# A change to a kernel

A Trainium2 kernel in raw Bass. Each change is traced through the code before it is run; then its result is given, and at the end why.

## The inputs

From the reference program:

~~~python
D_MODEL = 1024
BATCH = 1
SEQ = 256
DEPTH = 2
CHUNK = 64
SB_BLOCK = 128
EPS = 1e-6
GLA_HEADS = 4
GLA_HEAD_K = 64
GLA_HEAD_V = 128
GLA_DK = GLA_HEADS * GLA_HEAD_K
GLA_DV = GLA_HEADS * GLA_HEAD_V
GLA_GATE_RANK = 16
GLA_GATE_NORMALIZER = 16.0
SB_HEADS = 8
SB_HEAD_DIM = 64
SB_D = SB_HEADS * SB_HEAD_DIM
MIX_WIDTH = GLA_DV + SB_D
IN_WIDTH = 2 * GLA_DK + 2 * GLA_DV + GLA_GATE_RANK + 3 * SB_D
CONV_WIDTH = 31
D_FF = -(-8 * D_MODEL // (3 * 256)) * 256
N_EVEN = (DEPTH + 1) // 2
N_ODD = DEPTH // 2
DEPTH_2 = 1
GRID_W = 64
CTX_LEN = 256
MLA_HEADS = 4
MLA_Q_LORA = 256
MLA_KV_LORA = 128
MLA_NOPE = 128
MLA_ROPE = 64
MLA_V = 128
MLA_WIDTH = MLA_HEADS * MLA_V
ROPE_BASE = 10000.0
ATTN_BLOCK = 128
HG_HEADS = 4
HG_K = 128
HG_V = 64
HG_WIDTH = HG_HEADS * HG_V
HG_CHUNK = 64
FN_GROUPS = 4
FN_GROUP_DIM = 64
FN_WIDTH = FN_GROUPS * FN_GROUP_DIM
MIX_WIDTH_2 = MLA_WIDTH + HG_WIDTH + FN_WIDTH
FFN_HIDDEN = -(-8 * D_MODEL // (3 * 256)) * 256
O_CQ = 0
def setup_inputs(seed=0):
    out = dict(first_inputs(seed))
    for name, value in second_inputs(seed + 1).items():
        if name != "x":
            out[name + "_2"] = value
    return out
def setup_inputs(seed=0):
    import zlib
    import numpy as np
    out = dict(_drawn_inputs(seed))
    spreads = {}
    factors = {'hy_sb_q_norm': 4.834,
     'hy_sb_k_norm': 5.265,
     'cv_b_pw1': 5.537,
     'cv_b_dw': 2.832,
     'cv_ln_b': 5.964,
     'cv_b_pw2': 3.645,
     'ctx_2': 3.852,
     'b_mod_2': 2.721,
     'norm1_g_2': 8.0,
     'norm2_g_2': 16.706,
     'q_norm_g_2': 8.0,
     'kv_norm_g_2': 8.0,
     'hg_norm_g_2': 8.0}
    for name, (base, spread) in spreads.items():
        noise = np.random.default_rng([zlib.crc32(name.encode()), seed]).standard_normal(out[name].shape)
        drawn = base * np.exp(spread * noise) if base else spread * noise
        out[name] = __import__('jax').numpy.asarray(drawn.astype(out[name].dtype))
    for name, factor in factors.items():
        out[name] = (out[name] * factor).astype(out[name].dtype)
    return out
~~~

## The kernel

This version passes the check below. Parts that the changes do not touch are left out, as marked.

~~~python
from contextlib import ExitStack
import numpy as np
P = 128
D, T, KT = 1024, 256, 8
FT = 22
BLK = 16
UNIT = BLK * P
SLOTS, RAW_SLOTS = 3, 2
CHUNK = 64
TAPS = 31
ON_DVE = 1
TAPS_BY = (0, 3, 6, 11, 16, 21, 26, 31)
EPS = 1e-6
N_IN1, N_OUT, N_PW1, N_IN2 = 12, 4, 8, 11
N_FFN = 33
# ... lines 16 to 19 left out
U_FFN = [U_OUT1 + N_OUT, 0, 0]
U_PW1 = U_FFN[0] + N_FFN
U_PW2 = U_PW1 + N_PW1
# ... lines 23 to 49 left out
def program(nc, A):
# ... lines 51 to 54 left out
    with ExitStack() as ctx:
        sems = {}
        def S(name):
            if name not in sems:
                sems[name] = ctx.enter_context(nc.semaphore(name))
            return sems[name]
        base = -(-nc.sbuf_base // 64) * 64
        def at(name, kib, cols, dt=F32, parts=P):
            return nc.alloc_sbuf_tensor_at(name, [parts, cols], dt, offset=base + int(kib * 1024))
        raw = at("raw", 0, RAW_SLOTS * UNIT)[:, :].rearrange("p (s n) -> p s n", s=RAW_SLOTS)
# ... lines 65 to 72 stand in the diff
        h_lo = at("h_lo", 124, 4 * T, F32R)[:, :].rearrange("p (j f t) -> p j f t", j=2, f=2)
        RSK = at("RSK", 136.875, 2)[:, :]
        SG = at("SG", 128, 2 * T)[:, :].rearrange("p (f t) -> p f t", f=2)
        HF = at("HF", 130, 2 * T)[:, :].rearrange("p (f t) -> p f t", f=2)
        XT = at("XT", 112, 2 * D)[:, :].rearrange("p (t d) -> p t d", t=2)
        SSQ = SG[:, 0, 0:4]
        RS = at("RS", 132, T)[:, :]
# ... lines 80 to 95 left out
        PS = ctx.enter_context(nc.psum_tensor("PS", [P, 8, 512], F32))[:, :, :]
# ... lines 97 to 123 left out
        U4 = [at(f"U4{r}", kib, 4 * PACKT)[:, :].rearrange("p (g t) -> p g t", g=4)
              for r, kib in enumerate((120, 124.5, 104, 190))]
        PADT = T + 32
        CU = at("CU", 156, KT * PADT)[:, :].rearrange("p (k t) -> p k t", k=KT)
        PWR = at("PWR", 177, 4 * T)[:, :].rearrange("p (f t) -> p f t", f=2)
        SIG = at("SIG", 166, 2 * T)[:, :].rearrange("p (f t) -> p f t", f=2)
        CTX = at("CTX", 168, KT * T)[:, :].rearrange("p (k t) -> p k t", k=KT)
# ... lines 131 to 136 stand in the diff
        QQ = at("QQ", 128, 1024)[:, :]
        KC = at("KC", 172, 1024)[:, :]
        XO = at("XO", 176, 6 * T)[:, :].rearrange("p (n t) -> p n t", n=6)
        CKV = at("CKV", 182, 1024)[:, :].rearrange("p (n t) -> p n t", n=2)
        HI = at("HI", 186, 1024)[:, :].rearrange("p (s t n) -> p (s t) n", s=2, t=2)
        mlw = at("mlw", 140, N_MLW)[:, :]
# ... lines 143 to 195 left out
        def split_hi(act, u, slot, rslot, n):
            act.wait_ge(S(f"raw_loaded{rslot}"), n * 16)
            if not (isinstance(u, int) and u < SLOTS):
                act.wait_ge(S("unit_done"), u - (SLOTS - 1))
            nc.scalar.activation(w_hi[:, slot, :], raw[:, rslot, :], ACT.Copy).then_inc(S("hi_done"), 1)
        def split_lo(dve, u, slot, rslot):
            dve.wait_ge(S("hi_done"), u + 1)
            dve.tensor_tensor(w_lo[:, slot, :], raw[:, rslot, :], w_hi[:, slot, :].bitcast(F32),
                              ALU.subtract).then_inc(S("lo_done"), 1)
        def hi(act, u):
            if u < UNITS:
                split_hi(act, u, u % SLOTS, u % RAW_SLOTS, u // RAW_SLOTS + 1)
        def lo(dve, u):
            if u < UNITS:
                split_lo(dve, u, u % SLOTS, u % RAW_SLOTS)
        def split_mm(out, H, L, xh, xl, start, stop, **kw):
            nc.tensor.matmul(out, H, xh, start=start, stop=False, **kw)
            nc.tensor.matmul(out, H, xl, start=False, stop=False, **kw)
            return nc.tensor.matmul(out, L, xh, start=False, stop=stop, **kw)
        def idle_products(bank, n):
            for _ in range(n):
                nc.tensor.matmul(PS[:, bank, :], zero[:, 0:P], zero, start=True, stop=True)
        def wblk(slot, b):
            return w_hi[:, slot, b * P:(b + 1) * P], w_lo[:, slot, b * P:(b + 1) * P]
        def feature_unit(slot, outs, src, wait_k=None, middle=None, mixed=False):
            for nb in range(2):
                if nb == 1 and middle is not None:
                    middle()
                for k in range(KT):
                    if nb == 0 and wait_k is not None:
                        wait_k(k)
# ... lines 227 to 232 stand in the diff
                if k == 2 and after_two is not None:
                    after_two()
                blocks = [wblk(slot, nb * KT + k) for nb in range(2)]
                wait_hi(k)
                for nb, (H, L) in enumerate(blocks):
                    nc.tensor.matmul(outs[nb], H, a_hi[:, k, src, :], start=k == 0 and not (one_bank and nb), stop=False,
                                     skip_group_check=True)
                    nc.tensor.matmul(outs[nb], L, a_hi[:, k, src, :], start=False, stop=False, skip_group_check=True)
                wait_lo(k)
                for nb, (H, L) in enumerate(blocks):
                    last = nc.tensor.matmul(outs[nb], H, a_lo[:, k, src, :], start=False, stop=k == KT - 1,
                                            skip_group_check=True)
            return last
        def token_unit(slot, outs, wait_k=None, middle=None):
            for n, (s, t, out) in enumerate(outs):
                if n == 1 and middle is not None:
                    middle()
                for k in range(KT):
                    if n == 0 and wait_k is not None:
                        wait_k(k)
                    wh, wl = (w[:, slot, k * 256:(k + 1) * 256] for w in (w_hi, w_lo))
                    xh, xl = (a[:, k, s, t * P:(t + 1) * P] for a in (a_hi, a_lo))
                    nc.tensor.matmul(out, xh, wh, start=k == 0, stop=False)
                    nc.tensor.matmul(out, xl, wh, start=False, stop=False)
                    last = nc.tensor.matmul(out, xh, wl, start=False, stop=k == KT - 1)
            return last
# ... lines 259 to 266 left out
        HALF = {0: 0, 1: 0, 2: 0, 3: 0}
# ... lines 268 to 277 left out
        def norm_factor(act, n, after):
# ... lines 279 to 281 left out
            else:
                rs, ss = RS, PS[:, NORM_ROW.get(n, 6), 0:T]
            nc.scalar.activation(rs, ss, ACT.Ln, scale=1.0 / D, bias=prm_eps).then_inc(S("norm_ln"), 1)
            act.wait_ge(S("norm_ln"), n + 1)
            nc.scalar.activation(rs, rs, ACT.Exp, scale=-0.5).then_inc(S("norm_rs"), 1)
            if after:
                table(after)
        def norm_act(act, n, shift=None, split=True, before=None, after=None, meanwhile=None, units=None,
# ... lines 290 to 307 left out
            for j in range(4):
                if shift is None:
                    act.wait_ge(S("norm_hn"), 8 * NORM_HN[n] + 2 * j + 2)
                    nc.scalar.activation(a_hi[:, 2 * j:2 * j + 2, 0, :], HN[:, 2 * j:2 * j + 2, :], ACT.Copy)\
                        .then_inc(S("norm_hi"), 1)
                else:
                    for k in (2 * j, 2 * j + 1):
                        act.wait_ge(S("norm_hn"), 8 * NORM_HN[n] + k + 1)
                        nc.scalar.activation(a_hi[:, k, 0, :], HN[:, k, :], ACT.Identity, bias=shift(k))\
# ... lines 317 to 338 left out
        def ctx_hi(act, j):
            for k in (2 * j, 2 * j + 1):
                act.wait_ge(S("ctx_hn"), k + 1)
                i = nc.scalar.activation(a_hi[:, k, 1, :], HN[:, k, :], ACT.Identity, bias=MOD[:, k, 1:2])
            i.then_inc(S("ctx_hi_done"), 1)
        def ctx_lo(dve, j):
            dve.wait_ge(S("ctx_hi_done"), j + 1)
            for k in (2 * j, 2 * j + 1):
                i = dve.scalar_tensor_tensor(a_lo[:, k, 1, :], HN[:, k, :], MOD[:, k, 1:2],
                                             a_hi[:, k, 1, :].bitcast(F32), ALU.add, ALU.subtract)
            i.then_inc(S("act_lo"), 1)
        def folded_act(act, n, before=None, after=None, units=None, last=None):
# ... lines 351 to 353 left out
            for j in range(4):
# ... lines 355 to 357 left out
                for k in (2 * j, 2 * j + 1):
                    i = nc.scalar.activation(a_hi[:, k, HALF[n], :], X[:, k, :], ACT.Copy, scale=g[:, k:k + 1])
# ... lines 360 to 362 left out
            if last is not None:
                hi(act, last)
# ... lines 365 to 382 left out
        def wait_bank(eng, f, b):
            if b == 3:
                eng.wait_ge(S("unit_done"), U_FFN[f] + N_FFN)
# ... lines 386 to 424 left out
        def token_sums(pe, n, banks):
            row = NORM_ROW.get(n, 6)
            for b in banks:
                t, e = b // 2, b % 2
                if b == 0:
                    pe.wait_ge(S("norm_rs"), n)
# ... lines 431 to 457 left out
        def fold_squares(dve, n):
            for i, w in enumerate((4, 2, 1) if n else (4, 2)):
                first = i == 0
                dve.wait_ge(*((S("norm_sq"), 4 * n + 4) if first else (S("sq_folded"), SQ_FOLDS.get(n - 1, 0) + i)))
                dve.tensor_tensor(SQ[:, 0:w, :], SQ[:, 0:w, :], SQ[:, w:2 * w, :], ALU.add).then_inc(S("sq_folded"), 1)
        def fold_pair(dve, n):
            dve.wait_ge(S("norm_sq"), 4 * n + 2)
            dve.tensor_tensor(SQ[:, 0:2, :], SQ[:, 0:2, :], SQ[:, 2:4, :], ALU.add).then_inc(S("sq_folded"), 1)
        def norm_pe(pe, n):
            if n:
                pe.wait_ge(S("norm_rs"), n)
            pe.wait_ge(S("sq_folded"), SQ_FOLDS[n])
            tiles = (0, 1) if n == 0 else (0, 1, 4, 5, 6, 7)
            for k in tiles:
                if k in (4, 6):
                    pe.wait_ge(S("norm_sq"), 4 * n + k // 2 + 1)
                i = nc.tensor.matmul(PS[:, 6, 0:T], ones, SQ[:, k, :], start=k == 0, stop=k == tiles[-1],
                                     skip_group_check=True)
            i.then_inc(S("norm_ss"), 1)
        def norm_tokens_pe(pe, n):
            pe.wait_ge(S("norm_rs"), n)
# ... lines 479 to 482 left out
        def norm_dve(dve, n, gain, shift):
            dve.wait_ge(S("norm_rs"), n + 1)
            if n == 4:
                wait_laid(dve, 1, 3)
            def low(k):
                dve.wait_ge(S("norm_hi"), NORM_HI[n] + k + 1)
                dve.scalar_tensor_tensor(a_lo[:, k, 0, :], HN[:, k, :], shift(k), a_hi[:, k, 0, :].bitcast(F32),
                                         ALU.add, ALU.subtract).then_inc(S("act_lo"), 1)
# ... lines 491 to 524 left out
        def out_units_pe(pe, u0, event, update, src=0, sums=None):
            for j in range(N_OUT):
# ... lines 527 to 531 left out
                if j == 0 and event == "cv":
                    feature_unit_by_input(u % SLOTS, outs, src, lambda k: pe.wait_ge(S("cv_hi"), k // 2 + 1),
                                          lambda k: wait_act(pe, event, k), True).then_inc(S("unit_done"), 1)
                    continue
                feature_unit(u % SLOTS, outs, src, (lambda k: wait_act(pe, event, k)) if j == 0 else None)\
                    .then_inc(S("unit_done"), 1)
            if sums:
                norm_pe(pe, sums)
        PAIRS = FT // 2
# ... lines 541 to 545 left out
        def ffn_pe(pe, f, event, norm=None):
            u0 = U_FFN[f]
            src = HALF[norm] if norm else 0
            turns = (PAIRS - 1) // 2
            def gate_up(u, slot, part, bank, j, first=False, middle=None):
# ... lines 551 to 553 left out
                for t in range(2):
# ... lines 555 to 558 left out
                    for e in range(4):
# ... lines 560 to 566 left out
                        i = nc.tensor.matmul(out, a_lo[:, k, src, ts], wh, start=False, stop=k == KT - 1,
                                             skip_group_check=True)
                    if part == 1 and t == 0:
                        i.then_inc(S("gu_half"), 1)
                i.then_inc(S("unit_done"), 1)
            def gate_up_by_input(u, slot, part, bank):
                pe.wait_ge(S("lo_done"), u + 1)
                for e in range(4):
# ... lines 575 to 582 left out
                    for t in range(2):
                        out, ts = PS[:, bank + t, :], slice(t * P, (t + 1) * P)
                        i = nc.tensor.matmul(out, a_lo[:, k, 0, ts], wh, start=False, stop=k == KT - 1,
                                             skip_group_check=True)
                        if k == KT - 1 and t == 0:
                            i.then_inc(S("gu_half"), 1)
                i.then_inc(S("unit_done"), 1)
# ... lines 590 to 596 left out
            def down_tokens(u, slot, j, par_, parts=(0, 1)):
# ... lines 598 to 604 left out
                if 1 in parts:
                    i.then_inc(S("unit_done"), 1)
# ... lines 607 to 621 left out
            def down_ends():
                j, slot = PAIRS - 1, (u0 + N_FFN - 1) % SLOTS
# ... lines 624 to 637 left out
                earlier(1, 1).then_inc(S("unit_done"), 1)
# ... lines 639 to 642 left out
                final(1, 1).then_inc(S("unit_done"), 1)
            def turn(i, o, last=False, first=False):
                for r in range(2):
                    u, slot = u0 + 2 + 6 * o + 3 * r, (u0 + 2 + 3 * r) % SLOTS
                    j, par_ = i * 2 + (1 + r + 2 * o), (1 + r) % 2
                    bank = 4 + 2 * par_
# ... lines 649 to 666 left out
            if norm:
                pe.wait_ge(S("norm_rs"), norm + 1)
# ... lines 669 to 683 left out
        def ffn_act(act, f, folded=False, between=None):
            u0 = U_FFN[f]
            turns = (PAIRS - 1) // 2
            def gates(u, bank, j):
                for t in range(2):
                    if t == 0:
                        act.wait_ge(S("gu_half"), j + (f * PAIRS + 1))
                    else:
                        act.wait_ge(S("unit_done"), u + 1)
# ... lines 693 to 701 left out
            def scaled_hi(i, w, j):
                act.wait_ge(S("raw_scaled"), j + 1)
                act.wait_ge(S("unit_done"), i * 6 + w - (SLOTS - 1))
                nc.scalar.activation(w_hi[:, w % SLOTS, :], raw[:, w % RAW_SLOTS, :], ACT.Copy).then_inc(S("hi_done"), 1)
            def turn(i, o, meanwhile=None, last=False):
                for r in range(2):
                    v = u0 + 2 + 6 * o + 3 * r
                    j, par_ = i * 2 + (1 + r + 2 * o), (1 + r) % 2
                    bank = 4 + 2 * par_
# ... lines 711 to 717 left out
                    if f == 2 and last and r == 1:
# ... lines 719 to 721 left out
                    gates(i * 6 + (v + 1), bank, j)
                    ahead(i, v + 4)
            if f == 0:
                act.wait_ge(S("norm_rs"), 2)
# ... lines 726 to 729 left out
            else:
                hi(act, u0 + 2)
                hi(act, u0 + 3)
                if folded:
                    act.wait_ge(S("norm_rs"), 2 * f + 2)
# ... lines 735 to 743 left out
            turn(0, turns - 1, last=True)
# ... lines 745 to 751 left out
        def mod_rows(dve, op):
# ... lines 753 to 758 left out
            dve.tensor_tensor_reduce(out=MODJ, in0=modraw[:, n % 2, :], in1=CROW[:, c, :], scale=1.0, scalar=0.0,
                                     op0=ALU.mult, op1=ALU.add, accum_out=MOD[:, n, c:c + 1]).then_inc(S("mod_done"), 1)
        def ffn_dve(dve, f, folded=False, between=None, mods=None):
            u0 = U_FFN[f]
            turns = (PAIRS - 1) // 2
            def products(bank, j):
                for t in range(2):
                    dve.wait_ge(S("silu_done"), (j + f * PAIRS) * 2 + (t + 1))
                    if folded:
                        dve.scalar_tensor_tensor(HF[:, t, :], PS[:, bank + t, T:2 * T], RSK[:, t:t + 1], SG[:, t, :],
                                                 ALU.mult, ALU.mult).then_inc(S("hf_done"), 1)
                    else:
                        dve.tensor_tensor(HF[:, t, :], SG[:, t, :], PS[:, bank + t, T:2 * T], ALU.mult)\
                            .then_inc(S("hf_done"), 1)
            def hidden_lo(bank, j, par_):
                dve.wait_ge(S("h_hi_done"), j + (f * PAIRS + 1))
                dve.tensor_tensor(h_lo[:, par_].rearrange("p f t -> p (f t)"), PS[:, bank, :],
                                  h_hi[:, par_].rearrange("p f t -> p (f t)").bitcast(F32), ALU.subtract)\
                    .then_inc(S("h_lo_done"), 1)
            def ahead(i, w):
                if not (isinstance(i, int) and i * 6 + w >= UNITS):
                    split_lo(dve, i * 6 + w, w % SLOTS, w % RAW_SLOTS)
# ... lines 781 to 783 left out
            def scaled(i, w):
                dve.wait_ge(S(f"raw_loaded{w % RAW_SLOTS}"), (i * 3 + (w // RAW_SLOTS + 1)) * 16)
                both = raw[:, w % RAW_SLOTS, :].rearrange("p (f d) -> p f d", f=2)
                dve.tensor_tensor(both, both, G2R.unsqueeze(1).to_broadcast([P, 2, D]), ALU.mult).then_inc(S("raw_scaled"), 1)
            def turn(i, o, meanwhile=None, last=False):
                for r in range(2):
                    v = u0 + 2 + 6 * o + 3 * r
                    j, par_ = i * 2 + (1 + r + 2 * o), (1 + r) % 2
                    bank = 4 + 2 * par_
# ... lines 793 to 796 left out
                    hidden_lo(bank ^ 2, j - 1, 1 - par_)
# ... lines 798 to 800 left out
                    if f == 2 and last and r == 1:
                        scaled(i, v + 3)
                    ahead(i, v + 3)
                    products(bank, j)
                    if f < 2 and last and r == 1:
                        hidden_lo(bank, j, par_)
# ... lines 807 to 829 left out
            turn(0, turns - 1, last=True)
# ... lines 831 to 848 left out
                    token_copy(dve.tensor_copy, b).then_inc(S("xt_copied"), 1)
                norm_dve(dve, 4, lambda k: GSC[:, 0, k:k + 1], lambda k: MOD[:, k, 0:1])
                lo(dve, u0 + N_FFN + 1)
        epsc = at("epsc", 207.1875, 2)[:, :]
        prm_eps = epsc[:, 0:1]
        QK_BANK = (6, 6, 4, 5)
# ... lines 855 to 860 stand in the diff
        def half(e):
            return slice(64 * e, 64 * e + 64)
        GLA_MM = {"ranks": 1, "factors": 2, "gate": 3, "keys": 4, "updates": 5, "outputs": 6, "sums": 7}
        GLA_MM = {"ranks": 1, "factors": 2, "gate": 3, "keys": 4, "updates": 5, "outputs": 6, "sums": 7}
        block = ctx.enter_context(nc.Block())
        @block.sync
        def _(sp):
# ... lines 868 to 882 left out
            for u in range(RAW_SLOTS, UNITS):
                if U_PW1 + 4 + ON_DVE <= u < U_PW1 + 4 + KT:
                    packed(u - U_PW1 - 4)
# ... lines 886 to 893 left out
        def _(pe):
# ... lines 895 to 905 left out
            def factor_columns():
                pe.wait_ge(S("norm_rs"), 1)
                for t in range(2):
                    i = nc.tensor.matmul(PS[:, 7, t:t + 1], RS[0:1, t * P:(t + 1) * P], ones[0:1, 0:1], start=True,
                                         stop=True)
                i.then_inc(S("gla_mm"), 1)
            def in1_by_input(u, middle=None):
                outs = [PS[:, 4 + u, t * T:(t + 1) * T] for t in range(2)]
                for k in range(KT):
# ... lines 915 to 925 left out
                    for t, out in enumerate(outs):
                        xh, xl = (a[:, k, 0, t * P:(t + 1) * P] for a in (a_hi, a_lo))
                        nc.tensor.matmul(out, xh, wh, start=k == 0 and t == 0, stop=False, skip_group_check=True)
                        nc.tensor.matmul(out, xl, wh, start=False, stop=False, skip_group_check=True)
                        last = nc.tensor.matmul(out, xh, wl, start=False, stop=k == KT - 1, skip_group_check=True)
                last.then_inc(S("unit_done"), 1)
            def in1(u, middle=None):
# ... lines 933 to 936 left out
                if u in (6, 7):
                    last = token_unit(u % SLOTS, [(0, t, outs[t]) for t in range(2)], None, middle)
                else:
                    last = feature_unit(u % SLOTS, outs, 0, middle=middle)
                last.then_inc(S("unit_done"), 1)
            def qk_ss(j):
                pe.wait_ge(S("qk_sq"), j + 1)
                if j == 0:
                    pe.wait_ge(S("norm_rs"), 1)
# ... lines 946 to 999 left out
            def sb_z(g):
# ... lines 1001 to 1009 left out
                for e in range(2):
                    r, b = half(e), SB_BANK[g] + e
                    kT, qT = QKN[r, g * T:(g + 1) * T], QKN[r, 1024 + g * T:1024 + (g + 1) * T]
                    nc.tensor.matmul(PS[:, b, 0:256], kT[:, 0:P], qT, start=True, stop=False, skip_group_check=True)
                    i = nc.tensor.matmul(PS[:, b, 256:384], kT[:, P:T], qT[:, P:T], start=False, stop=False,
                                         skip_group_check=True)
                i.then_inc(S("sb_z"), 1)
            def sb_between(g):
                pe.wait_ge(S("sb_keep"), g + 1)
                for e in range(2):
                    nc.tensor.matmul(PS[:, SB_BANK[g] + e, 0:384], minus, SBM[:, g % 2, e, :], start=False, stop=False,
                                     skip_group_check=True)
                    i = nc.tensor.matmul(PS[:, SB_BANK[g] + e, 128:256], minus_all, SBM[:, g % 2, e, 256:384],
                                         start=False, stop=True, skip_group_check=True)
# ... lines 1024 to 1035 left out
            def out1(j, ks, blocks=range(2)):
# ... lines 1037 to 1040 left out
                for nb in blocks:
                    for k in ks:
                        wait_act(pe, "o1", k)
                        H, L = wblk(u % SLOTS, nb * KT + k)
                        i = split_mm(PS[:, b, nb * T:(nb + 1) * T], H, L, a_hi[:, k, 1, :], a_lo[:, k, 1, :],
                                     k + nb == 0, k == KT - 1, skip_group_check=True)
                if KT - 1 in ks:
                    i.then_inc(S("unit_done"), 1)
# ... lines 1049 to 1082 left out
                                             U4[k % 4][:, g, 4 * q:4 * q + T], start=q == 0, stop=q == 7)
                i.then_inc(S("conv_done"), 1)
            for j in range(N_PW1):
                u = U_PW1 + j
                pe.wait_ge(S("lo_done"), u + 1)
                if j >= 2:
# ... lines 1089 to 1100 stand in the diff
                    conv(j - 2)
            conv(6)
            for k in range(ON_DVE, KT - 1):
                pe.wait_ge(S("cv_read"), k + 1 - ON_DVE)
                nc.tensor.matmul(PS[:, 6, 0:T], ones, HN[:, k, :], start=k == ON_DVE, stop=False)
            pe.wait_ge(S("cv_tap"), ON_DVE * (TAPS + 1))
# ... lines 1107 to 1124 left out
            CTX_AHEAD = (2, KT)
            def context_products(nb, ks):
                pe.wait_ge(S("lo_done"), U_IN2 + 1)
                for k in ks:
                    wait_act(pe, "ctx", k)
                    H, L = wblk(U_IN2 % SLOTS, nb * KT + k)
                    split_mm(PS[:, nb, T:2 * T], H, L, a_hi[:, k, 1, :], a_lo[:, k, 1, :], k == 0, k == KT - 1,
                             skip_group_check=True)
            def first_in2_unit():
                for k in range(KT):
                    wait_hi_tile(pe, 4, k)
                    for nb in range(2):
                        H, L = wblk(U_IN2 % SLOTS, nb * KT + k)
                        src, out = (0, PS[:, nb, 0:T]) if k < CTX_AHEAD[nb] else \
                            (slice(0, 2), PS[:, nb, :].rearrange("p (s t) -> p s t", s=2))
                        nc.tensor.matmul(out, H, a_hi[:, k, src, :], start=False, stop=False, skip_group_check=True)
                        nc.tensor.matmul(out, L, a_hi[:, k, src, :], start=False, stop=False, skip_group_check=True)
                    wait_lo_tile(pe, "mix2", k)
                    for nb in range(2):
                        H, L = wblk(U_IN2 % SLOTS, nb * KT + k)
                        src, out = (0, PS[:, nb, 0:T]) if k < CTX_AHEAD[nb] else \
                            (slice(0, 2), PS[:, nb, :].rearrange("p (s t) -> p s t", s=2))
                        i = nc.tensor.matmul(out, H, a_lo[:, k, src, :], start=False, stop=k == KT - 1,
                                             skip_group_check=True)
# ... lines 1149 to 1177 left out
            for j in range(N_IN2):
# ... lines 1179 to 1189 left out
                if j == 0 or 3 <= j <= 6:
                    outs = [PS[:, b + nb, :].rearrange("p (s t) -> p s t", s=2) for nb in range(2)]
                    if j == 0:
                        i = first_in2_unit()
                    else:
                        i = feature_unit(u % SLOTS, outs, slice(0, 2))
                elif j == 7:
                    for s in range(2):
                        i = token_unit(u % SLOTS, [(s, t, PS[:, b + s, t * T:(t + 1) * T]) for t in range(2)])
# ... lines 1199 to 1201 left out
                else:
                    i = feature_unit(u % SLOTS, [PS[:, b, nb * T:(nb + 1) * T] for nb in range(2)], 0)
                i.then_inc(S("unit_done"), 1)
# ... lines 1205 to 1220 left out
            def ml_queries(blocks, b):
                for n, nb in enumerate(blocks):
                    for k in range(2):
                        i = nc.tensor.matmul(PS[:, b + n // 2, (n % 2) * T:(n % 2 + 1) * T],
                                             uq[:, k, nb * P:(nb + 1) * P], CQN[:, k, :], start=k == 0, stop=k == 1)
# ... lines 1226 to 1397 left out
            for m in MIX_ORDER[1]:
                pe.wait_ge(S("act_lo"), ACT_LO["o2"] + MIX_ORDER[1].index(m) + 1)
                for nb in range(2):
                    for k in (2 * m, 2 * m + 1):
                        H, L = wblk(U_OUT2 % SLOTS, nb * KT + k)
                        i = split_mm(PS[:, 4, nb * T:(nb + 1) * T], H, L, o_hi[:, k, :], o_lo[k // 4][:, k % 4, :],
                                     m == MIX_ORDER[1][0] and k % 2 + nb == 0, m == MIX_ORDER[1][-1] and k % 2 == 1,
                                     skip_group_check=True)
            i.then_inc(S("unit_done"), 1)
            for j in range(1, N_OUT):
# ... lines 1408 to 1410 left out
                feature_unit((U_OUT2 + j) % SLOTS, [PS[:, 4 + j % 2, nb * T:(nb + 1) * T] for nb in range(2)], 0,
                             mixed=True)\
                    .then_inc(S("unit_done"), 1)
# ... lines 1414 to 1418 left out
        def _(act):
# ... lines 1420 to 1425 left out
            def first_tiles(j):
                wait_x(act, 0, j)
                for k in (2 * j, 2 * j + 1):
                    i = nc.scalar.activation(a_hi[:, k, 0, :], X[:, k, :], ACT.Copy, scale=g[:, k:k + 1])
# ... lines 1430 to 1457 left out
            def copy_proj(u):
                act.wait_ge(S("unit_done"), u + 1)
# ... lines 1460 to 1513 left out
            act.wait_ge(S("gla_mm"), GLA_MM["sums"])
# ... lines 1515 to 1554 left out
            mix_split_act(act, 0, mix1_ready, (3,))
            folded_act(act, 1, after=SILU, units=U_OUT1, last=U_FFN[0] + 2)
            ffn_act(act, 0, True)
            token_folded_act(act, 2, 0, SIGMOID, U_PW1 + 2)
            def conv_read(k):
                act.wait_ge(S("conv_done"), k + 1 - ON_DVE)
# ... lines 1561 to 1566 stand in the diff
                nc.scalar.activation(SIG[:, j % 2, :], PWR[:, j % 2, T:2 * T], ACT.Sigmoid,
                                     bias=prm("bpw1", 8 + j)).then_inc(S("sig_done"), 1)
                if j:
                    hi(act, U_PW1 + j + 2)
                if j == 1:
                    ctx_squares(act)
# ... lines 1573 to 1590 left out
            nc.scalar.activation(RS, RS, ACT.Ln, bias=prm_eps).then_inc(S("ln_a"), 1)
            act.wait_ge(S("ln_a"), 3)
            nc.scalar.activation(RS, RS, ACT.Exp, scale=-0.5).then_inc(S("ln_a"), 1)
            table(SILU)
            for j in range(4):
# ... lines 1596 to 1600 left out
                nc.scalar.activation(a_hi[:, 2 * j:2 * j + 2, 1, :], SQ[:, 2 * j:2 * j + 2, :], ACT.Copy)\
# ... lines 1602 to 1614 left out
            for j in range(N_IN2):
# ... lines 1616 to 1639 left out
                act.wait_ge(S("unit_done"), u + 1)
                if j == 0:
                    i = nc.scalar.activation(CKV, PS[:, 0:2, :], ACT.Copy)
                elif j < 3:
                    i = nc.scalar.activation(QQ[:, (j - 1) * 512:j * 512], PS[:, b, :], ACT.Sigmoid)
                elif j < 7:
# ... lines 1646 to 1650 left out
                elif j == 7:
# ... lines 1652 to 1798 left out
        def _(dve):
# ... lines 1800 to 1829 left out
            dve.wait_ge(S("norm_rs"), 1)
            dve.wait_ge(S("gla_mm"), GLA_MM["ranks"])
            dve.tensor_tensor(GLR, PS[0:16, 3, 0:T], RS[0:16, :], ALU.mult).then_inc(S("glr_done"), 1)
            def copy_proj(u):
                dve.wait_ge(S("unit_done"), u + 1)
# ... lines 1835 to 1850 left out
            for a in range(2):
                dve.tensor_scalar(LA[:, a * T:(a + 1) * T], PS[:, 3, a * T:(a + 1) * T], prm("bgate", a), 0.0,
                                  ALU.add, ALU.min).then_inc(S("gate_read"), 1)
# ... lines 1854 to 1858 left out
            dve.tensor_tensor_scan(CUM, RESET, LA, 0.0, ALU.mult, ALU.add).then_inc(S("gla_step"), 1)
            dve.wait_ge(S("gla_step"), 2)
            cum = CUM.rearrange("p (m c) -> p m c", c=CHUNK)
            dve.tensor_tensor(KEND.rearrange("p (m c) -> p m c", c=CHUNK),
                              cum[:, :, CHUNK - 1:CHUNK].to_broadcast([P, 8, CHUNK]), cum, ALU.subtract)\
# ... lines 1864 to 1872 left out
            for n in range(4):
                for a in range(2):
# ... lines 1875 to 1877 left out
                    else:
                        dve.wait_ge(S("state_done"), 2 * n + a - 1)
                        dve.scalar_tensor_tensor(ST[:, n, a, :], ST[:, n - 1, a, :], DEC[:, a * 4 + n:a * 4 + n + 1], U,
                                                 ALU.mult, ALU.add).then_inc(S("state_done"), 1)
# ... lines 1882 to 1903 left out
            md = sbmask.rearrange("p (b n) -> p b n", b=3)[:, 0:3:2, :].unsqueeze(1).to_broadcast([P, 2, 2, P])
            def sb_keep(g):
# ... lines 1906 to 1909 left out
                dve.scalar_tensor_tensor(m, z, 0.0, l, ALU.max, ALU.add).then_inc(S("sb_v"), 1)
# ... lines 1911 to 1913 left out
            def sb_logs(g):
# ... lines 1915 to 1917 left out
                dve.scalar_tensor_tensor(SBZ[:, g % 3], PS[:, SB_BANK[g]:SB_BANK[g] + 2, 0:384], 0.0,
                                         SBBIAS.rearrange("p b n -> p (b n)").unsqueeze(1).to_broadcast([P, 2, 384]),
                                         ALU.min, ALU.add).then_inc(S("sb_lz2"), 1)
# ... lines 1921 to 1945 left out
            def residual_units(u0, add, norm=None, sums=None):
                if u0 != U_OUT1:
                    lo(dve, u0 + 2)
                for j in range(N_OUT):
                    dve.wait_ge(S("unit_done"), u0 + j + 1)
                    add(j)
                    if norm and j:
                        folded_lo(dve, norm, j - 1)
                    if sums and j == 2:
                        fold_pair(dve, sums)
                    if j < 2 or j < 3 and not sums:
                        lo(dve, u0 + j + 3)
                if sums:
# ... lines 1959 to 1962 left out
            def plain(j):
                ks = slice(2 * j, 2 * j + 2)
                dve.tensor_tensor(X[:, ks, :], X[:, ks, :], PS[:, OUT1_BANK[j], :].rearrange("p (k t) -> p k t", k=2),
                                  ALU.add).then_inc(S("x_updated"), 1)
# ... lines 1967 to 1971 left out
            def taps_laid(k):
                if k >= ON_DVE + 2:
                    dve.wait_ge(S("conv_done"), k - 1 - ON_DVE)
                dve.tensor_tensor(W4[:, k % 2].rearrange("p g q m -> p (g q) m"),
                                  cst[:, CST["diag"][0]:CST["diag"][0] + 32].unsqueeze(1).to_broadcast([P, 32, 32]),
                                  prm("wdw", 32 * k, 32).unsqueeze(2).to_broadcast([P, 32, 32]), ALU.mult)\
                    .then_inc(S("w4_built"), 1)
            def scaled(k):
                dve.wait_ge(S("unit_done"), U_PW1 + k + 1)
                if k == 0:
# ... lines 1982 to 1987 stand in the diff
            def gate(k):
                dve.wait_ge(S("sig_done"), k + 1)
                dve.scalar_tensor_tensor(CU[:, k, TAPS - 1:TAPS - 1 + T], PWR[:, k % 2, 0:T], prm("bpw1", k),
                                         SIG[:, k % 2, :], ALU.add, ALU.mult).then_inc(S("cu_done"), 1)
            def tap(n):
                k, j = n // TAPS, n % TAPS
                sums = (HN[:, k, :], SQ[:, 6 + k, :])
                out, moved, w = sums[j % 2], CU[:, k, j:j + T], prm("wdw", 32 * k + j)
                if j >= 2:
                    dve.wait_ge(S("cv_tap"), k * (TAPS + 1) + j - 1)
                    i = dve.scalar_tensor_tensor(out, moved, w, out, ALU.mult, ALU.add)
                elif j == 1:
                    i = dve.tensor_scalar(out, moved, w, None, ALU.mult)
                else:
                    dve.wait_ge(S("cu_done"), k + 1)
                    i = dve.tensor_scalar(out, moved, w, prm("bdw", k), ALU.mult, ALU.add)
                i.then_inc(S("cv_tap"), 1)
                if j == TAPS - 1:
                    dve.wait_ge(S("cv_tap"), (k + 1) * (TAPS + 1) - 1)
                    dve.tensor_tensor(sums[0], sums[0], sums[1], ALU.add).then_inc(S("cv_tap"), 1)
            lo(dve, U_PW1 + 2)
            for k in range(KT):
# ... lines 2010 to 2013 left out
                if k:
                    lo(dve, U_PW1 + k + 2)
# ... lines 2016 to 2020 left out
            def without(ks):
                dve.tensor_tensor(HN[:, ks, :], HN[:, ks, :], MU.unsqueeze(1).to_broadcast([P, ks.stop - ks.start, T]),
# ... lines 2023 to 2031 left out
            dve.tensor_tensor(RS, MU, MU, ALU.mult).then_inc(S("ln_d"), 1)
# ... lines 2033 to 2037 left out
            dve.scalar_tensor_tensor(RS, PS[:, 6, T:2 * T], 1.0 / D, RS, ALU.mult, ALU.subtract).then_inc(S("ln_d"), 1)
# ... lines 2039 to 2042 left out
            for k in range(KT):
                dve.scalar_tensor_tensor(HN[:, k, :], HN[:, k, :], prm("lng", k), RS, ALU.mult, ALU.mult)\
                    .then_inc(S("ln_d"), 1)
            for j in range(4):
                ks = slice(2 * j, 2 * j + 2)
                dve.wait_ge(S("cv_hi"), j + 1)
                dve.tensor_tensor(a_lo[:, ks, 1, :], SQ[:, ks, :], a_hi[:, ks, 1, :].bitcast(F32), ALU.subtract)\
                    .then_inc(S("act_lo"), 1)
            def biased(j):
                for e in range(2):
                    k = 2 * j + e
                    i = dve.scalar_tensor_tensor(X[:, k, :], PS[:, 4 + j % 2, e * T:(e + 1) * T], prm("bpw2", k),
                                                 X[:, k, :], ALU.add, ALU.add)
# ... lines 2056 to 2058 left out
            dve.tensor_tensor(MOD[:, 0:16, :], MOD[:, 0:16, :], prm("bmod", 0, 16).unsqueeze(2).to_broadcast([P, 16, 2]),
                              ALU.add).then_inc(S("modv"), 1)
            dve.wait_ge(S("modv"), 1)
            for n, c in enumerate((0, 1)):
                dve.scalar_tensor_tensor(GSC[:, n, :], MOD[:, 8:16, c], 1.0, prm("n1g", 0, 8), ALU.add, ALU.mult)\
# ... lines 2064 to 2072 left out
            dve.tensor_tensor(MOD[:, 16:48, 0], MOD[:, 16:48, 0], prm("bmod", 16, 32), ALU.add).then_inc(S("modv"), 1)
            dve.wait_ge(S("modv"), 4)
            dve.scalar_tensor_tensor(GSC[:, 2, :], MOD[:, 32:40, 0], 1.0, prm("n2g", 0, 8), ALU.add, ALU.mult)\
# ... lines 2076 to 2087 left out
            def hg_context(d):
                for h in range(4):
# ... lines 2090 to 2092 left out
                    i = dve.tensor_tensor_scan(f, f, ones[:, 0:1].to_broadcast([P, T]), 1.0, ALU.mult, ALU.mult)
# ... lines 2094 to 2098 left out
            def hg_copy(g):
# ... lines 2100 to 2103 left out
                mask = c2("lmask")[:, mi * 64:(mi + 1) * 64].bitcast(I32).unsqueeze(1).to_broadcast([P, 8, 64])
# ... lines 2105 to 2150 left out
            def hg_states(d, steps):
# ... lines 2152 to 2158 left out
                for c in steps:
# ... lines 2160 to 2165 left out
                    dve.tensor_tensor(dst, dst, PS[:, b, col:col + T], ALU.add).then_inc(S("hg_state"), 1)
# ... lines 2167 to 2177 left out
            dve.wait_ge(S("unit_done"), U_OUT2)
# ... lines 2179 to 2199 left out
            dve.tensor_tensor(QR, QR, QP, ALU.add).then_inc(S("rope"), 1)
# ... lines 2201 to 2274 left out
        def _(pool):
# ... lines 2276 to 2287 left out
            pool.wait_ge(S("unit_done"), U_OUT2)
# ... lines 2289 to 2325 left out
    after = (i[:, None] > i[None, :]).astype(np.float32)
    before = (i[:, None] < i[None, :]).astype(np.float32)
# ... lines 2328 to 2413 left out
~~~

## The check

Each version is built for the chip and then run in the instruction-level simulator with its race detector on. The run must end, and the outputs must be finite and agree with the reference within bounds. A version can fail by a data race, a semaphore race, a deadlock, NaN or inf, wrong values, a read of memory that it has not written, or a refusal by the build. The simulator fills memory that was never written with NaN and refuses most reads of bytes that still belong to an earlier tile.

## Change 1, to the kernel above

~~~diff
--- before.py
+++ after.py
@@ -65,8 +65,8 @@
         w_hi = at("w_hi", 16, SLOTS * UNIT, F32R)[:, :].rearrange("p (s n) -> p s n", s=SLOTS)
         w_lo = at("w_lo", 40, SLOTS * UNIT, F32R)[:, :].rearrange("p (s n) -> p s n", s=SLOTS)
         X = at("X", 64, KT * T)[:, :].rearrange("p (k t) -> p k t", k=KT)
-        a_hi = at("a_hi", 72, KT * 2 * T, F32R)[:, :].rearrange("p (k s t) -> p k s t", k=KT, s=2)
-        a_lo = at("a_lo", 88, KT * 2 * T, F32R)[:, :].rearrange("p (k s t) -> p k s t", k=KT, s=2)
+        a_both = at("a_both", 72, 2 * KT * 2 * T, F32R)[:, :].rearrange("p (w k s t) -> p w k s t", w=2, k=KT, s=2)
+        a_hi, a_lo = a_both[:, 0], a_both[:, 1]
         SQ = at("SQ", 104, KT * T)[:, :].rearrange("p (k t) -> p k t", k=KT)
         HN = at("HN", 112, KT * T)[:, :].rearrange("p (k t) -> p k t", k=KT)
         h_hi = at("h_hi", 120, 4 * T, F32R)[:, :].rearrange("p (j f t) -> p j f t", j=2, f=2)
@@ -131,6 +131,7 @@
         SQC0 = at("SQC0", 201, 5 * T)[:, :].rearrange("p (k t) -> p k t", k=5)
         SQC1 = at("SQC1", 129, 3 * T)[:, :].rearrange("p (k t) -> p k t", k=3)
         MU = at("MU", 176, T)[:, :]
+        PWL = at("PWL", 194.5, 2 * T)[:, :]
         FG = at("FG", 156, 4096)[:, :].rearrange("p (s d h t) -> p s d h t", s=2, d=2, h=4)
         KG = at("KG", 104, 4096)[:, :].rearrange("p (s d h t) -> p s d h t", s=2, d=2, h=4)
         QG = at("QG", 120, 2048)[:, :].rearrange("p (d h t) -> p d h t", d=2, h=4)
@@ -227,6 +228,15 @@
                     H, L = wblk(slot, nb * KT + k)
                     xh, xl = (o_hi[:, k, :], o_lo[k // 4][:, k % 4, :]) if mixed else (a_hi[:, k, src, :], a_lo[:, k, src, :])
                     last = split_mm(outs[nb], H, L, xh, xl, k == 0, k == KT - 1)
+            return last
+        def feature_unit_wide(slot, bank, src):
+            for nb in range(2):
+                out = PS[:, bank + nb, :].rearrange("p (w t) -> p w t", w=2)
+                for k in range(KT):
+                    H, L = wblk(slot, nb * KT + k)
+                    nc.tensor.matmul(out, H, a_both[:, :, k, src, :], start=k == 0, stop=False, skip_group_check=True)
+                    last = nc.tensor.matmul(out[:, 0, :], L, a_both[:, 0, k, src, :], start=False, stop=k == KT - 1,
+                                            skip_group_check=True)
             return last
         def feature_unit_by_input(slot, outs, src, wait_hi, wait_lo, one_bank=False, after_two=None):
             for k in range(KT):
@@ -855,6 +865,9 @@
         HG_TILES = (2, 3, 0, 1)
         def hg_updated(d, n):
             return (7, T * (n // 2)) if n % 2 == d else (6, T)
+        WIDE_PW1 = range(2, 7)
+        def PW1_BANK(j):
+            return 6 - 2 * (j % 2)
         IN2_BANK = (0, 4, 5, 2, 0, 2, 0, 2, 4, 5, 4)
         def IN1_BANK(u):
             return u - 2 if u in (2, 3) else 4 + u % 2
@@ -1089,12 +1102,16 @@
                     pe.wait_ge(S("pw_done"), j - 1)
                 if 0 < j < 3:
                     pe.wait_ge(S("x_updated"), (0, 5, 8)[j])
+                if j == 2:
+                    pe.wait_ge(S("norm_rs"), 3)
                 outs = [PS[:, 4 + j % 2, g * T:(g + 1) * T] for g in range(2)]
                 if j == 0:
                     feature_unit_by_input(u % SLOTS, outs, 0, lambda k: pe.wait_ge(S("norm_hi"), 4 * 2 + k // 2 + 1),
                                           lambda k: wait_act(pe, "mix1", k), True,
                                           lambda: token_pairs(pe, 0, (2, 3))).then_inc(S("unit_done"), 1)
                     token_sums(pe, 2, (0, 2, 1, 3))
+                elif j in WIDE_PW1:
+                    feature_unit_wide(u % SLOTS, PW1_BANK(j), 0).then_inc(S("unit_done"), 1)
                 else:
                     feature_unit(u % SLOTS, outs, 0).then_inc(S("unit_done"), 1)
                 if j >= ON_DVE + 2:
@@ -1561,6 +1578,13 @@
                 nc.scalar.activation(HN[:, k, :], PS[:, k % 4, 0:T], ACT.Identity, bias=prm("bdw", k))\
                     .then_inc(S("cv_read"), 1)
             for j in range(N_PW1):
+                if j in WIDE_PW1:
+                    act.wait_ge(S("unit_done"), U_PW1 + j + 1)
+                    if j > 2:
+                        act.wait_ge(S("pw_sum"), j - 2)
+                    nc.scalar.activation(PWL.rearrange("p (a t) -> p a t", a=2),
+                                         PS[:, PW1_BANK(j):PW1_BANK(j) + 2, :].rearrange("p a (w t) -> p a w t", w=2)[:, :, 1, :],
+                                         ACT.Copy).then_inc(S("pw_low"), 1)
                 act.wait_ge(S("pw_done"), j + 1)
                 if j >= 2:
                     act.wait_ge(S("cu_done"), j - 1)
@@ -1982,6 +2006,16 @@
                     dve.wait_ge(S("norm_rs"), 3)
                 if k >= 2:
                     dve.wait_ge(S("cu_done"), k - 1)
+                if k in WIDE_PW1:
+                    wide = PS[:, PW1_BANK(k):PW1_BANK(k) + 2, :].rearrange("p a (w t) -> p a w t", w=2)[:, :, 0, :]
+                    sums = PWR[:, k % 2, :].rearrange("p (a t) -> p a t", a=2)
+                    dve.wait_ge(S("pw_low"), k - 1)
+                    dve.tensor_tensor(sums, wide, PWL.rearrange("p (a t) -> p a t", a=2), ALU.add)\
+                        .then_inc(S("pw_sum"), 1)
+                    dve.wait_ge(S("pw_sum"), k - 1)
+                    dve.tensor_tensor(sums, sums, RS.unsqueeze(1).to_broadcast([P, 2, T]), ALU.mult)\
+                        .then_inc(S("pw_done"), 1)
+                    return
                 dve.tensor_tensor(PWR[:, k % 2, :].rearrange("p (a t) -> p a t", a=2),
                                   PS[:, 4 + k % 2, :].rearrange("p (a t) -> p a t", a=2),
                                   RS.unsqueeze(1).to_broadcast([P, 2, T]), ALU.mult).then_inc(S("pw_done"), 1)
~~~

### Trace

1. The diff, hunk by hunk.
- Hunk 1: `a_hi` and `a_lo` become halves of `a_both`, at 72 KiB.
- Hunk 2: new buffer `PWL` at 194.5 KiB, 2*T floats.
- Hunk 3: new `feature_unit_wide`, writing PSUM banks `bank` and `bank + 1`.
- Hunk 4: `WIDE_PW1 = range(2, 7)`; `PW1_BANK(j)` is 6 for even j and 4 for odd j.
- Hunk 5: PE waits for `norm_rs` 3 at j == 2; wide units replace narrow ones at j = 2..6.
- Hunk 6: ACT copies the right half of both banks into `PWL`, incrementing `pw_low`.
- Hunk 7: DVE adds `PWL` to the left half (`pw_sum`), multiplies by `RS` (`pw_done`) and returns.

2. `a_both`. Each old tensor had 8*2*256 = 4096 floats, 16 KiB: 72 to 88 and 88 to 104. The new tensor has 8192 floats, 72 to 104, with w outermost. `a_both[:, 0]` begins at 72 KiB and `a_both[:, 1]` at 88 KiB, each with the old (k s t) order. Every older use keeps its address and shape, and `SQ` still starts at 104.

3. Matmul shapes. `a_both[:, :, k, src, :]` with src 0 is [128, 2, 256], step 4096 between hi and lo: 512 moving columns, the limit. `out` is one whole 2 KiB bank viewed as [128, 2, 256]. Partitions come from dim 0 on both. The operands remain F32R, written through F32R views.

4. Accumulation. Is anything cleared midway? At k = 0 the H matmul starts over all 512 columns, so the bank's bits are cleared and then set. The L matmul into `out[:, 0, :]` has `start=False` and adds. For k = 1..7 both add. The left half becomes H·hi + L·hi and the right half H·lo, the same three products as `split_mm`. The right half's last matmul has `stop=False`; the Trainium skill says that `last_mm` has no observable effect, and `skip_group_check` is set. nb = 1 starts in another bank, so its clear does not reach nb = 0.

5. Input readiness. `feature_unit_wide` has no wait of its own on `a_lo`. Unit 0 precedes it on PE and runs `wait_act(pe, "mix1", k)` for all k before its last products. Is the half right? Norm 2 writes `HALF[2]` = 0, and the wide call passes src 0.

6. Bank reuse among units. j = 0 uses bank 4, 1 uses 5, 2 uses 6 and 7, 3 uses 4 and 5, 4 uses 6 and 7, 5 uses 4 and 5, 6 uses 6 and 7, and 7 uses 5. PE waits for `pw_done` j - 1, meaning `scaled(j - 2)` is finished. At j = 3 that is 2, so units 0 and 1 have left banks 4 and 5. At j = 4 it is 3: `scaled(2)` is done, and it had waited for `pw_low` 1, so ACT's read is ordered too. At j = 7 it is 6, covering `scaled(5)` and its copy. While PE fills one pair, ACT and DVE read the other.

7. First use of banks 6 and 7. Bank 6 is the default norm row. `norm_factor` for n = 2 reads it with Ln, then Exp raises `norm_rs` to 3, and PE waits for that value at j = 2. Could that wait hang? `token_sums` follows unit 0 on the same queue, before j = 2, and ACT runs `token_folded_act(act, 2, ...)` before its PW1 loop, so the producer is ahead. For remaining token work, PE at j = 2 also waits for `x_updated` 8. The banks that `token_pairs` writes are left out; 8 looks like four updates from the first residual and four from this one, which would leave no pair unread in bank 7.

8. Bank 6 after the loop. `nc.tensor.matmul(PS[:, 6, 0:T], ones, HN[:, k, :], start=k == ON_DVE, ...)` starts after `cv_read` 1, which alone says nothing of `scaled(6)`. Before it on PE stands `conv(6)`, which multiplies `U4[k % 4]`, packed from `CU[:, 6]`. That channel is written by `gate(6)`, after `sig_done` 7, after `pw_done` 7. The pack's own wait lines are left out, but its data cannot exist earlier. So unit 6's reads from banks 6 and 7 have ended.

9. ACT and DVE in one bank. ACT reads columns 256..511 and DVE columns 0..255 of the same two banks, which would collide if concurrent. DVE waits for `pw_low` k - 1: 1 at k = 2, 3 at k = 4, 5 at k = 6. The copies raise it to exactly these, so DVE's read begins after ACT's. ACT's next copy goes to the other pair.

10. `PWL` reuse. At j = 3 ACT waits for `pw_sum` 1, the value raised when k = 2 has read `PWL`; at j = 6 it waits for 4, raised by k = 5. Each overwrite follows its last reader. j = 2 has no such wait and has no earlier `PWL` reader.

11. `PWR`. The add writes `PWR[:, k % 2, :]`. Its old readers are the sigmoid and `gate(k - 2)`; the line `dve.wait_ge(S("cu_done"), k - 1)` stands before the wide block, and `gate(k - 2)` itself followed that sigmoid. The multiply reads what the add wrote on the same engine; `dve.wait_ge(S("pw_sum"), k - 1)` orders them, as the skill requires for a DVE read after write. Sigmoid waits for `pw_done` j + 1, raised only by the multiply. `pw_done` still gets one increment per k.

12. Operand rules. The DVE add has one PSUM input and one SBUF input; the multiply has two SBUF inputs starting at partition 0. ACT reads [128, 2, 256] across two banks, a smaller form of the `CKV` copy from `PS[:, 0:2, :]`. All dtypes are fp32.

13. Deadlock. DVE's `scaled(k)` now waits for ACT's copy at iteration k. ACT reaches it after iteration k - 1: the sigmoid, needing `pw_done` k, and `hi(U_PW1 + k + 1)`, needing `unit_done` U_PW1 + k - 1. Neither needs `scaled(k)`. The copy needs unit k, whose `lo` was issued on DVE before `scaled(k)`: `lo(dve, U_PW1 + 2)` before the loop for k = 2, and `lo(dve, U_PW1 + k + 2)` from k = 1 for later units. The placement of `conv_read` in ACT's loop is left out; a read of `conv(j - 2)` at iteration j would need `gate(j - 2)`, `taps_laid(j - 2)` and units up to j, so no cycle shows.

14. `PWL` bytes: 2048 B, 194.5 to 196.5 KiB. `U4[3]` starts at 190; `U4[0]` and `U4[1]` sit 4.5 KiB apart, so each is at most 4.5 KiB and `U4[3]` ends by 194.5. `SQC0` starts at 201, `HI` ends at 190. Whether an unprinted buffer lives in 194.5 to 196.5 at this time, such as a constant or modulation row, cannot be formed from the printed lines. It is the main remaining risk.

15. Weighing. Products, counts, bank turns and both engines' reads close on printed lines. The riskiest new access is the wide unit 2 writing banks 6 and 7, closed by `pe.wait_ge(S("norm_rs"), 3)` with `x_updated` 8; next is the unseen neighbourhood of `PWL`, whose failure would be a race or a refused read. The forecast is a pass.

Verdict before the run: it passes the check (chance of passing: 77 in 100).

### Result

The version passed the check.

## Why change 1 passed

A near version read memory that it had not written, or went out of bounds:

~~~text
RuntimeError: Attempt to read data for sbuf tensor a_both_55 (id: 12) accessed memory that's potentially conflicting with
  - a_hi_53 (line 63, 
~~~

From that version to this one:

~~~diff
--- before.py
+++ after.py
@@ -66,7 +66,6 @@
         w_lo = at("w_lo", 40, SLOTS * UNIT, F32R)[:, :].rearrange("p (s n) -> p s n", s=SLOTS)
         X = at("X", 64, KT * T)[:, :].rearrange("p (k t) -> p k t", k=KT)
-        a_hi = at("a_hi", 72, KT * 2 * T, F32R)[:, :].rearrange("p (k s t) -> p k s t", k=KT, s=2)
-        a_lo = at("a_lo", 88, KT * 2 * T, F32R)[:, :].rearrange("p (k s t) -> p k s t", k=KT, s=2)
         a_both = at("a_both", 72, 2 * KT * 2 * T, F32R)[:, :].rearrange("p (w k s t) -> p w k s t", w=2, k=KT, s=2)
+        a_hi, a_lo = a_both[:, 0], a_both[:, 1]
         SQ = at("SQ", 104, KT * T)[:, :].rearrange("p (k t) -> p k t", k=KT)
         HN = at("HN", 112, KT * T)[:, :].rearrange("p (k t) -> p k t", k=KT)
~~~

The change could most easily have broken at the first wide product, which reads `a_both[:, :, k, src, :]`. The activations there are written only through `a_hi` and `a_lo`. The line `a_hi, a_lo = a_both[:, 0], a_both[:, 1]` makes those names views of one allocation, so each write counts as a write of `a_both`.

The near version kept `at("a_hi", 72, ...)` and `at("a_lo", 88, ...)` as separate tensors and laid `at("a_both", 72, ...)` over the same 32 KiB. The only lines that differ are these allocations. Its message says a read of `a_both_55` touched memory potentially conflicting with `a_hi_53`. The bytes belonged to another tensor, although the address was right. The printed message is cut off and does not name the reading instruction; it is likely the H matmul in `feature_unit_wide`.

The deciding rule comes from the message and the check's statement: the simulator refuses most reads of bytes under an allocation other than the one that holds them. In the near version the addresses and the values at them would be the same, so a chip would likely compute correctly; that is not run.

The other risk, ACT and DVE reading one PSUM bank, closes with `dve.wait_ge(S("pw_low"), k - 1)`: values 1 to 5 for k = 2 to 6, each reached only after ACT's copy.

The trace in hindsight. Steps 6 to 13 decided the forecast: bank turns, the `pw_low` and `pw_sum` counts, operand rules and wait cycles recount correctly. Step 2 is incomplete: it shows that addresses are unchanged, but does not ask under which allocation the bytes are written before `a_both` is read, the point that the near version failed on. Step 7's reading of `x_updated` 8 ("looks like") and step 8's pack waits rested on left-out lines. The pass settles, for the simulator, step 14's doubt about `PWL` at 194.5 KiB, step 7's doubt about bank 7 and step 13's about `conv_read`.

To carry over. When a change reads two existing SBUF buffers through one combined tensor, check that the old names become views of that tensor; this simulator refuses most reads through a second allocation of bytes written through the first, even at identical addresses. Overlap alone is not refused: `HN` and `XT` both start at 112 KiB in the kernel that passes.
